# A change to a kernel

A Trainium2 kernel in raw Bass. Each change is traced through the code before it is run; then its result is given, and at the end why.

## The inputs

From the reference program:

~~~python
D_MODEL = 1024
BATCH = 1
SEQ = 1024
DEPTH = 2
DEC_BATCH = 8
DEC_SEQ = 8
PAST_LEN = 2048
PAGE_SIZE = 128
N_REC_LAYERS = (DEPTH + 1) // 2
N_ATT_LAYERS = DEPTH // 2
EPS = 1e-6
RET_HEADS = 4
RET_DK = 64
RET_DV = 128
RET_CHUNK = 128
LRU_WIDTH = 512
LRU_BLOCKS = 4
LRU_BLOCK = LRU_WIDTH // LRU_BLOCKS
CONV_WIDTH = 4
LRU_C = 8.0
REC_SPLITS = (RET_HEADS * RET_DK, 2 * RET_HEADS * RET_DK, 2 * RET_HEADS * RET_DK + RET_HEADS * RET_DV,
              2 * RET_HEADS * RET_DK + 2 * RET_HEADS * RET_DV,
              2 * RET_HEADS * RET_DK + 2 * RET_HEADS * RET_DV + LRU_WIDTH)
REC_IN = 2 * RET_HEADS * RET_DK + 2 * RET_HEADS * RET_DV + 2 * LRU_WIDTH
REC_OUT = RET_HEADS * RET_DV + LRU_WIDTH
ATT_HEADS = 16
ATT_DH = D_MODEL // ATT_HEADS
PATTERNS = ((128, 1), (512, 4), (2048, 16))
MAX_WINDOW = 2048
ATT_BLOCK = 128
D_FF = -(-8 * D_MODEL // (3 * 256)) * 256
kernel_name = "retnet_griffin_longnet_hybrid_step"
~~~

The reference program's inputs, by name, type and shape:

~~~text
x_prompt: float32 [1, 1024, 1024]
x_sample: float32 [8, 8, 1024]
state_ret: float32 [1, 8, 4, 64, 128]
state_lru: float32 [1, 8, 512]
state_conv: float32 [1, 8, 3, 512]
cache_k: float32 [1, 8, 2048, 16, 64]
cache_v: float32 [1, 8, 2048, 16, 64]
norm_mix: float32 [2, 1024]
norm_ffn: float32 [2, 1024]
w_in_rec: float32 [1, 1024, 2560]
w_out_rec: float32 [1, 1024, 1024]
ret_norm_g: float32 [1, 4, 128]
conv_w: float32 [1, 4, 512]
conv_b: float32 [1, 512]
w_rgate: float32 [1, 4, 128, 128]
b_rgate: float32 [1, 512]
w_igate: float32 [1, 4, 128, 128]
b_igate: float32 [1, 512]
lru_lambda: float32 [1, 512]
w_in_att: float32 [1, 1024, 3072]
w_out_att: float32 [1, 1024, 1024]
q_norm_g: float32 [1, 64]
k_norm_g: float32 [1, 64]
w_ffn_gate: float32 [2, 1024, 2816]
w_ffn_up: float32 [2, 1024, 2816]
w_ffn_down: float32 [2, 2816, 1024]
~~~

## The kernel

This version passes the check below. Parts that the changes do not touch are left out, as marked.

~~~python
from contextlib import ExitStack
import numpy as np
import concourse.bass as bass
from concourse import mybir
F32 = mybir.dt.float32
F32R = mybir.dt.float32r
ALU = mybir.AluOpType
ACT = mybir.ActivationFunctionType
AX = mybir.AxisListType
P = 128
D = 1024
KT = D // P
SEQ = 1024
QT = SEQ // P
DB, DS = 8, 8
NS = DB * DS
# ... lines 17 to 19 left out
RH, DK, DV = 4, 64, 128
# ... lines 21 to 25 left out
CW = 364
NCH = 3
TW = CW * NCH
S0 = SEQ
TE = SEQ + NS
NT = QT + 1
BW = 256
BE = KT * BW
RING = 3
# ... lines 35 to 100 left out
def build(nc, a):
# ... lines 102 to 106 left out
    def sem(name):
        return ctx.enter_context(nc.semaphore(name))
    TB = TW * 4
    TA = (TB + 31) // 32 * 32
    O_X, O_HH, O_HL = 0, KT * TB, 2 * KT * TB
    O_WH = 3 * KT * TB
    O_WL = O_WH + RING * BE * 4
    O_RAW = O_WL + RING * BE * 4
    O_C = O_RAW + BE * 4
    O_WORK = O_C + 2080
    X = at("x_res", O_X, [P, KT, TW])
    HHI = at("h_hi", O_HH, [P, KT, TW], F32R)
    HLO = at("h_lo", O_HL, [P, KT, TW], F32R)
    WHI = at("w_hi", O_WH, [P, RING, BE], F32R)
    WLO = at("w_lo", O_WL, [P, RING, BE], F32R)
    RAW = at("w_raw", O_RAW, [P, BE])
    ident = at("ident", O_C, [P, P])
# ... lines 124 to 130 left out
    XN = at("x_natural", O_HH, [P, NT, D])
    G_MIX, G_FFN = (0, 8), (16, 24)
    V_CW, V_CB, V_BR, V_BI, V_LAM, V_RG = 32, 48, 52, 56, 60, 64
    PS = ctx.enter_context(nc.psum_tensor("psum", [P, 8, 512], F32))
    def dram(name, shape):
        return nc.dram_tensor(name, shape, F32, kind="Internal").ap()
    parkx = dram("park_x", [P, KT * TW])
    qtok = dram("q_tok", [NT * P, D])
    met = sem("stages_met")
    raw_in, wh_done, wl_done = sem("raw_in"), sem("wh_done"), sem("wl_done")
# ... lines 141 to 144 left out
    def load_block(sp, n, src, wait=True):
        if wait:
            sp.wait_ge(wl_done, n)
        sp.dma_start(RAW[:, :].rearrange("p (k c) -> p k c", k=src.shape[1]), src).then_inc(raw_in, 16)
# ... lines 149 to 152 left out
    def split_hi(act, n, slot, first=False):
        if not first:
            last_tile, count = BLOCK_END[n - RING]
            act.wait_ge(last_tile, count)
        act.wait_ge(raw_in, n * 16 + 16)
        act.activation(WHI[:, slot, :], RAW[:, :], ACT.Copy).then_inc(wh_done, 1)
    def split_lo(dve, n, slot):
        dve.wait_ge(wh_done, n + 1)
        dve.tensor_tensor(WLO[:, slot, :], RAW[:, :], WHI[:, slot, :].bitcast(F32),
                          ALU.subtract).then_inc(wl_done, 1)
    def fm_tile(pe, bank, slot, kcols, before, hi, lo, done, used=None, ks=None):
# ... lines 164 to 189 left out
    prep_sem = {k: sem(k) for k in PREP}
    SPREAD = ((6, 0, 4), (7, 4, 4), (6, 8, 1))
    def prep_wait(eng, use, k, value):
        if k in ("diag", "spread", "spread_out"):
            use -= use > 2
        if k in ("sq_in", "sq_sum", "sums"):
            use -= 1
        eng.wait_ge(prep_sem[k], use * PREP[k] + value)
# ... lines 198 to 203 left out
    def prep_hi(act, q, g, k):
        act.activation(HHI[:, k, :], X[:, k, :], ACT.Copy, scale=vec[:, g + k:g + k + 1]).then_inc(prep_sem["hh_in"], 1)
    def prep_square(act, q, k):
        to, added = sq_buffer(q, k)
        if added:
            prep_wait(act, q, "sq_sum", added)
        act.activation(to[:, 0:TE], X[:, k, 0:TE], ACT.Square).then_inc(prep_sem["sq_in"], 1)
    def prep_root(act, q, fm=True):
        prep_wait(act, q, "rchain", 2)
# ... lines 213 to 215 left out
    def spread_out(act, q, parts):
        for part in parts:
            bank, t, n = part
            prep_wait(act, q, "spread", SPREAD.index(part) + 1)
            w = min(n * P, TW - t * P)
            act.activation(R[:, t * P:t * P + w], PS[:, bank, 0:w], ACT.Copy).then_inc(prep_sem["spread_out"], 1)
    def prep_low(dve, q, g, k):
        prep_wait(dve, q, "hh_in", k + 1)
        dve.scalar_tensor_tensor(HLO[:, k, :], X[:, k, :], vec[:, g + k:g + k + 1],
                                 HHI[:, k, :].bitcast(F32), ALU.mult, ALU.subtract).then_inc(prep_sem["hl_in"], 1)
    def prep_add(dve, q, k):
        total, new = sq_buffer(q, 0)[0], sq_buffer(q, k)[0]
        prep_wait(dve, q, "sq_in", k + 1)
        if k > 1:
            prep_wait(dve, q, "sq_sum", k - 1)
        dve.tensor_tensor(total[:, 0:TE], total[:, 0:TE], new[:, 0:TE], ALU.add).then_inc(prep_sem["sq_sum"], 1)
    def prep_chain(dve, q, fm=True):
        c = prep_sem["rchain"]
        prep_wait(dve, q, "sums", 1)
# ... lines 235 to 238 left out
        if fm:
            prep_wait(dve, q, "spread_out", 3)
    def prep_reciprocal(dve, q):
        prep_wait(dve, q, "rchain", 1)
        dve.reciprocal(RU[:, :, :], RM[:, :, :]).then_inc(prep_sem["rchain"], 1)
    def prep_inverse(dve, q, fm=True):
        c = prep_sem["rchain"]
        prep_wait(dve, q, "rroot", 1)
        dve.tensor_tensor(RN[:, :, :], rtok[:, :, :], rtok[:, :, :], ALU.mult).then_inc(c, 1)
        prep_wait(dve, q, "rchain", 3)
        dve.tensor_tensor(RN[:, :, :], RN[:, :, :], RM[:, :, :], ALU.mult).then_inc(c, 1)
        prep_wait(dve, q, "rchain", 4)
        dve.tensor_scalar(RN[:, :, :], RN[:, :, :], -0.5, 1.5, ALU.mult, ALU.add).then_inc(c, 1)
        prep_wait(dve, q, "rchain", 5)
        dve.tensor_tensor(rtok[:, :, :], rtok[:, :, :], RN[:, :, :], ALU.mult).then_inc(c, 1)
        prep_wait(dve, q, "rchain", 6)
        if fm:
            dve.tensor_tensor(DIA[:, :, :], ident[:, :].unsqueeze(1).to_broadcast([P, NT, P]),
                              rtok[:, :, 0:1].to_broadcast([P, NT, P]), ALU.mult).then_inc(prep_sem["diag"], 1)
    def prep_sums(pe, q):
        prep_wait(pe, q, "sq_sum", KT - 1)
# ... lines 260 to 263 left out
    def prep_spread(pe, q, parts):
        prep_wait(pe, q, "diag", 1)
        for bank, t0, m in parts:
            if t0 == KT:
                prep_wait(pe, q, "spread_out", 1)
            for t in range(t0, t0 + m):
                r0 = t * P - win(t)
                mm = pe.matmul(PS[:, bank, (t - t0) * P:(t - t0 + 1) * P - r0], ones[:, :], DIA[:, t, r0:P],
                               start=True, stop=True)
            mm.then_inc(prep_sem["spread"], 1)
    def prep_tile(pe, q, n):
        def first(k):
            prep_wait(pe, q, "hl_in", k + 1)
            if k == KT - 1:
                prep_sums(pe, q)
        def second(k):
            if k == 1:
                prep_spread(pe, q, SPREAD[:2])
            if k == 4:
                prep_spread(pe, q, SPREAD[2:])
        return (first, second)[n]
    ld, vt_done, xt_in, xt_v, x_sq, cst = (sem(x) for x in
                                           ("loaded", "vec_turned", "x_turned", "x_out_dve", "x_squares", "consts"))
    SSX = at("x_sumsq", O_WORK + TA + 288, [P, NT])
    JUNK = [at(f"x_junk{i}", O_WORK + (4 + i) * TA, [P, D]) for i in range(2)]
    def s1_pool(pool):
        pool.memset(SSX[:, :], float(D)).then_inc(cst, 1)
        r = 0
        for name, n in (("norm_mix", 16), ("norm_ffn", 16), ("conv_w", 16), ("conv_b", 4), ("b_rgate", 4),
                        ("b_igate", 4), ("lru_lambda", 4)):
            src = a[name]
            src = (src[0] if name == "conv_w" else src).rearrange("a (k p) -> (a k) p", p=P)
            pool.dma_start(vecr[r:r + n, :], src).then_inc(ld, 16)
            r += n
        pool.dma_start(vecr[r:r + RH, :], a["ret_norm_g"][0]).then_inc(ld, 16)
        for i, name in enumerate(("q_norm_g", "k_norm_g")):
            pool.dma_start(gqk[:, i, :], a[name].to_broadcast([P, DH])).then_inc(ld, 16)
        pool.dma_start(mask4[:, :], a["c_mask"]).then_inc(ld, 16)
        pool.memset(ones[:, :], 1.0).then_inc(cst, 1)
        pool.memset(X[:, :, TE:TW], 0.0).then_inc(cst, 1)
# ... lines 304 to 351 stand in the diff
        prep_reciprocal(dve, 0)
    q2 = 0
    fm_in, fm_out, tm_in, tm_out = (sem(x + "_in0") for x in
                                                   ("fm_in", "fm_out", "tm_in", "tm_out"))
    xpark = sem("x_parked_0")
    COL = (6, 8, 7, 9, 0, 1, 2, 3, 4, 5)
    N_FM = 6
    XF, YF = (0, 1, 4, 5), (2, 3, 6, 7)
    for j in range(N_FM):
        BLOCK_END[j] = (fm_in, 2 * j + 2)
# ... lines 362 to 364 left out
    def tm_part(pe, bank, slot, t, ks, before=None, used=None, cols=None):
        w, n = (win(t), P) if cols is None else cols
        for i, k in enumerate(ks):
            if before is not None:
                before(k)
            for x, (st, mv) in enumerate(((HHI, WHI), (HHI, WLO), (HLO, WHI))):
                mm = pe.matmul(PS[0:n, bank, 0:BW], st[:, k, w:w + n], mv[:, slot, k * BW:(k + 1) * BW],
# ... lines 372 to 405 left out
    GR, GI, AA, SA, YB = (at(f"lru_{x}", w + (2 + i) * TA, [P, TW]) for i, x in enumerate(("r", "i", "a", "sa", "y")))
# ... lines 407 to 409 left out
    VC = [at(f"ret_v{i}", w + o, [P, RH * DV]) for i, o in enumerate((18432, 22528, 20480))]
    GG = [at(f"gate_{i}", w + o, [P, BW]) for i, o in enumerate((18432, 20480))]
    GT = [at(f"gate_tanh{i}", w + o, [P, BW]) for i, o in enumerate((19456, 21504))]
# ... lines 413 to 422 left out
    SQH, MH, UH, NH, CH = (at("ret_norm_" + x, w + 34464 + 32 * i, [P, RH]) for i, x in enumerate(
# ... lines 424 to 429 left out
    NQS, SOB = 4 * DS, (3, 0)
    QDS = at("ret_qds", O_X + 26624, [P, 2, DB, NQS])
    l_ld, l_st, l_ct, l_d, l_a, l_out, l_rows, l_sp, l_z, g_in, g_out = (sem("lru_" + x) for x in (
        "consts_in", "start_turned", "start_out", "dve", "act", "rows_in", "stored", "softplus", "zero", "gates_in",
        "gates_out"))
    (r_cst, r_tab, r_kt, r_att, r_o, r_s, r_ktok, r_attr, r_qd, r_str, r_oo, r_so, r_sld, r_sq, r_ch, r_rt, r_rs, r_rm) = (
        sem("ret_" + x) for x in ("cst", "tables", "kt_in", "att_in", "o_in", "s_in", "ktok_rdy", "att_rdy", "qd_rdy",
                                  "state_rdy", "o_out", "stored", "sample_in", "squares", "chain", "root", "rtok_in",
                                  "rtok_out"))
    (s_kt, s_att, s_kts, s_dec, s_o, s_km, s_kv, s_up, s_ss) = (sem("smp_ret_" + x) for x in (
        "kt", "att", "kts", "decayed", "o", "km", "kv", "update", "stored"))
    m_u, m_in, o_tr, o_te, h_free, c_hh, c_lo = (sem("mix_" + x) for x in (
        "gate", "gated", "turned", "placed", "operand_used", "hi", "lo"))
    GC = (2.0 / np.pi) ** 0.5
# ... lines 444 to 456 stand in the diff
    an = {x: n + 1 for n, x in enumerate([x for x in A_ORDER if x[0] not in ("w", "ri")])}
    GSEQ = [(0, 0), (0, 1), (1, 0), (1, 1)] + [(b, t) for t in range(2, NT) for b in range(2)]
    NGU = len(GSEQ)
    def rec_pe(pe):
        def gates(j, c):
            if c == 0:
                pe.wait_ge(l_d, dn["c2", j])
# ... lines 464 to 467 left out
            for bank, wt in ((6, WR), (7, WI)):
                n = min(CW, TE - c * CW)
                pe.matmul(PS[:, bank, 0:n], wt[:, j, :], XC[j % 2][:, c * CW:c * CW + n],
                          start=True, stop=True).then_inc(g_in, 1)
        def starts():
            pe.wait_ge(l_ld, 64)
            prep_wait(pe, q2, "spread_out", 3)
            for j in range(4):
                pe.transpose(PS[:, 6, j * 24:(j + 1) * 24], CR[:, j * P:(j + 1) * P], ident[0:24, 0:24])
                mm = pe.transpose(PS[:, 6, 128 + j * DB:128 + (j + 1) * DB], HR[:, j * P:(j + 1) * P], ident[0:DB, 0:DB])
            mm.then_inc(l_st, 1)
        def ends():
            pe.wait_ge(l_d, dn["m", 3])
            for j in range(4):
                mm = pe.transpose(PS[0:NO, 7, j * P:(j + 1) * P], GO[:, j, :], ident[:, :])
# ... lines 483 to 494 stand in the diff
                    gates(*GATES_AT[f, k])
# ... lines 496 to 503 stand in the diff
                pe.wait_ge(fm_out, f - 1)
            fm_tile(pe, 3 * (f % 2), f // 2 % RING, col_tiles(f % 2), hook(f), HHI, HLO, fm_in)
        def first(c):
            cs = slice(c * P, (c + 1) * P)
            if c == 0:
                pe.wait_ge(fm_out, 2 * N_FM)
            else:
                pe.wait_ge(r_ktok, c)
                pe.wait_ge(r_attr, c)
            for g in range(2):
                mm = pe.transpose(PS[:, 0, g * P:(g + 1) * P], QK[2 + g][:, cs], ident[:, :])
# ... lines 515 to 520 left out
        def second(c):
# ... lines 522 to 531 left out
            for h in range(RH):
                for r0 in (0, P // 2):
                    rs = slice(r0, r0 + P // 2)
                    pe.matmul(o[h][rs], ATT[:, h % 2, h // 2, rs], VC[c % 3][:, h * DV:(h + 1) * DV],
                              start=(h < 2), stop=False, skip_group_check=True, tile_position=(0, r0))
# ... lines 537 to 555 left out
        for t in range(NT):
            if t == 0:
                pe.wait_ge(wl_done, 7)
# ... lines 559 to 561 left out
            if t == 0:
                pe.wait_ge(wl_done, 8)
            unit(2 * t + 1, 7, t)
            if t >= 1:
                first(t - 1)
            if t == 1:
                pe.matmul(PS[0:NS, 4, 0:2], ident[P - NS:P, P - NS:P], rtok[P - NS:P, QT, :], start=True,
                          stop=True).then_inc(r_rs, 1)
        def sample_first():
            pe.wait_ge(r_ktok, NCHK)
            pe.wait_ge(r_attr, NCHK)
            for g in range(2):
                mm = pe.transpose(PS[0:NS, 0, g * P:(g + 1) * P], QK[2 + g][:, S0:TE], ident[:, :])
            mm.then_inc(s_kt, 1)
            for h in range(RH):
                mm = pe.matmul(PS[0:NS, 1 + h % 2, (h // 2) * NS:(h // 2 + 1) * NS], QK[2 + h // 2][par(h), S0:TE],
                               QK[h // 2][par(h), S0:TE], start=True, stop=True)
            mm.then_inc(s_att, 1)
        def sample_out():
# ... lines 581 to 588 left out
            for y in range(4):
                for g in range(2):
                    for b in (y, 4 + y):
                        r0 = b // 4 * NQS
                        for e in range(2):
                            h = 2 * g + e
                            mm = pe.matmul(PS[r0:r0 + NQS, SOB[e], g * DV:(g + 1) * DV], QDS[par(h), g, b, :],
                                           S0S[par(h), b, g, :], start=False, stop=(y == 3), skip_group_check=True,
                                           tile_position=(DK * e, r0))
            mm.then_inc(s_o, 1)
        def sample_state(r):
# ... lines 600 to 602 left out
            for i in range(4):
                for h in range(RH):
                    c0 = ((i % 2) * 2 + h // 2) * DV
                    mm = pe.matmul(PS[par(h), 1 + i // 2, c0:c0 + DV], KM[:, i, h, :], VS[0:NS, h * DV:(h + 1) * DV],
                                   start=True, stop=True)
            mm.then_inc(s_kv, 1)
        def turn(u):
# ... lines 610 to 616 left out
            for i in range(2):
                mm = pe.transpose(PS[:, 4 + u % 2, i * P:i * P + n], GT[u % 2][0:n, i * P:(i + 1) * P], ident[0:n, 0:n])
            mm.then_inc(o_tr, 1)
        for u, (b, t) in enumerate(GSEQ):
            if u in (0, 2):
                pe.wait_ge(wl_done, 9 + b)
# ... lines 623 to 634 left out
        return turn
    v3 = lambda t: t.rearrange("p (c w) -> p c w", c=NCH)
    def tok_scale(t, half):
        if t < QT:
            return RHF[:, t:t + 1] if half else rtok[:, t, 0:1]
        return RSM[:, 1:2] if half else RSM[:, 0:1]
    def rec_act(act):
        act.wait_ge(xt_v, NT)
# ... lines 643 to 655 stand in the diff
        act.wait_ge(l_sp, 2)
        act.activation(SC[:, 2, :], SC[:, 1, :], ACT.Ln, bias=1.0).then_inc(l_sp, 1)
        act.wait_ge(l_z, 4)
# ... lines 659 to 665 stand in the diff
                if j >= 2:
                    act.wait_ge(l_d, dn["i", j - 2])
                w3 = vec[:, V_CW + 12 + j:V_CW + 13 + j]
                cb = vec[:, V_CB + j:V_CB + j + 1]
                act.activation(XC[s][:, 0:SEQ], XB[s][:, CONV - 1:CONV - 1 + SEQ], ACT.Identity, bias=cb, scale=w3)
                op = act.activation(XC[s][:, S0:TE], XB[s][:, CONV - 1 + S0:CONV - 1 + TE], ACT.Identity, bias=cb, scale=w3)
            elif x == "q":
                act.wait_ge(fm_out, YF[j] + 1)
                op = act.activation(GE[j][:, :], YB[:, :], ACT.Square, scale=0.044715 ** 0.5)
            elif x == "gt":
                act.wait_ge(l_d, dn["gi", j])
                op = act.activation(GE[j][:, :], GE[j][:, :], ACT.Tanh, scale=GC)
            elif x == "ri":
# ... lines 679 to 681 left out
                for c in range(NCH):
                    cs = slice(c * CW, (c + 1) * CW)
                    act.wait_ge(g_in, 2 * (3 * j + c) + 1)
                    act.activation(GR[:, cs], PS[:, 6, 0:CW], ACT.Tanh, bias=SC[:, 4, j:j + 1], scale=0.5).then_inc(g_out, 1)
                    act.wait_ge(g_in, 2 * (3 * j + c) + 2)
                    act.activation(GI[:, cs], PS[:, 7, 0:CW], ACT.Tanh, bias=SC[:, 5, j:j + 1], scale=0.5).then_inc(g_out, 1)
                continue
            elif x == "e":
                act.wait_ge(g_out, 6 * j + 6)
                op = act.activation(AA[:, :], GR[:, :], ACT.Exp, bias=SC[:, 1, j:j + 1], scale=SC[:, 1, j:j + 1])
            elif x == "t":
                act.wait_ge(l_a, an["e", j])
                op = act.activation(GR[:, :], GR[:, :], ACT.Tanh, bias=SC[:, 6, j:j + 1], scale=SC[:, 6, j:j + 1])
            elif x == "a":
# ... lines 696 to 701 left out
        def values(t, half):
# ... lines 703 to 708 left out
            elif t == QT:
                act.wait_ge(r_cst, 3)
            elif t >= 3:
                act.wait_ge(r_s, t - 2)
            act.activation(to[0:n, half * BW:(half + 1) * BW], PS[0:n, 6 + u % 2, 0:BW], ACT.Copy,
                           scale=tok_scale(t, False)).then_inc(tm_out, 1)
        def squares(c):
# ... lines 716 to 720 left out
            for h in range(RH):
                src = PS[0:n, 3 + h % 2 if c < QT else SOB[h % 2], (h // 2) * DV:(h // 2 + 1) * DV]
                op = act.activation(ON[0:n, c, h * DV:(h + 1) * DV], src, ACT.Square, accum_out=SQH[0:n, h:h + 1])
# ... lines 724 to 738 left out
        act.activation(RHF[:, :], rtok[:, :, 0], ACT.Copy, scale=0.5).then_inc(r_rm, 1)
        for t in range(NT):
# ... lines 741 to 748 left out
            if t == 1:
                act.wait_ge(r_rs, 1)
                act.activation(RSM[:, 0:1], PS[0:NS, 4, 0:1], ACT.Copy)
                act.activation(RSM[:, 1:2], PS[0:NS, 4, 0:1], ACT.Copy, scale=0.5).then_inc(r_rm, 1)
        split_hi(act, 9, 9 % RING)
        def gate(u):
            b, t = GSEQ[u]
            n = P if t < QT else NS
            src = PS[0:n, 6 + u % 2, 0:BW]
# ... lines 758 to 762 left out
            act.activation(GG[u % 2][0:n, :], src, ACT.Copy, scale=tok_scale(t, False))
            act.activation(GT[u % 2][0:n, :], src, ACT.Tanh, scale=tok_scale(t, True)).then_inc(tm_out, 1)
        def place(u):
            b, t = GSEQ[u]
            n, c0 = (P, t * P) if t < QT else (NS, S0)
# ... lines 768 to 770 left out
            for i in range(2):
                h = 2 * b + i
                op = act.activation(OTP[:, h, c0:c0 + n], PS[:, 4 + u % 2, i * P:i * P + n], ACT.Copy,
                                    scale=vec[:, V_RG + h:V_RG + h + 1])
            op.then_inc(o_te, 1)
        def high(i):
# ... lines 777 to 781 left out
            if k >= 4:
                op = act.activation(HHI[:, k, :], GE[k - 4][:, :], ACT.Copy, scale=0.5)
            else:
# ... lines 785 to 787 left out
                op = act.activation(HHI[:, k, :], OTP[:, k, :], ACT.Copy)
            op.then_inc(c_hh, 1)
        for u in range(NGU):
# ... lines 791 to 794 left out
            if u == 0:
# ... lines 796 to 798 left out
                act.activation(KTS[:, :, :].rearrange("p h k -> p (h k)"), PS[0:NS, 0, 0:RH * DK],
                               ACT.Copy).then_inc(s_kts, 1)
                root(NCHK - 1)
            if u == 8:
                split_hi(act, 10, 10 % RING)
# ... lines 804 to 811 left out
        place(NGU - 2)
        place(NGU - 1)
        for i in range(4, KT):
            high(i)
        split_hi(act, 11, 11 % RING)
        split_hi(act, 12, 12 % RING)
        act.wait_ge(s_ss, 64)
# ... lines 819 to 829 stand in the diff
        dve.tensor_tensor(SC[:, 7, :], SC[:, 3, :], SC[:, 2, :], ALU.add).then_inc(l_sp, 1)
        dve.tensor_scalar(SC[:, 4:6, :], vec[:, V_BR:V_BR + 8].rearrange("p (a b) -> p a b", a=2), 0.5, None, ALU.mult)
        dve.wait_ge(l_sp, 5)
        dve.tensor_scalar(SC[:, 1, :], SC[:, 7, :], -LRU_C / 2, None, ALU.mult)
        dve.tensor_scalar(SC[:, 6, :], SC[:, 7, :], LRU_C / 4, None, ALU.mult).then_inc(l_sp, 1)
        dve.wait_ge(l_z, 2)
        prep_wait(dve, q2, "spread_out", 3)
        def evac(f):
            dve.wait_ge(fm_in, f + 1)
# ... lines 839 to 843 left out
            elif f in YF:
                if f == YF[0]:
                    dve.wait_ge(xpark, 16)
                    prep_wait(dve, q2, "hh_in", KT)
# ... lines 848 to 850 left out
            b0 = 3 * (f % 2)
            dve.tensor_tensor(v3(to), PS[:, b0:b0 + 3, 0:CW], v3(R[:, :]), ALU.mult).then_inc(fm_out, 1)
        n = 0
        rows = lambda t: t[:, S0:TE].rearrange("p (b s) -> p b s", b=DB)
        for x, j in D_ORDER:
            s = j % 2
            if x == "ev":
                evac(j)
                continue
            if x == "w":
                split_lo(dve, j, j % RING)
# ... lines 862 to 868 left out
            a0, b0 = rows(AA)[:, :, 0], rows(GI)[:, :, 0]
            if x == "xs":
                if j == 0:
# ... lines 872 to 876 left out
                    prep_wait(dve, q2, "hh_in", KT)
                dve.wait_ge(fm_out, XF[j] + 1)
                dve.tensor_copy(XPS[:, s, :, CONV - 1:], XB[s][:, CONV - 1 + S0:CONV - 1 + TE].rearrange("p (b s) -> p b s", b=DB))
                op = dve.tensor_copy(XPS[:, s, :, 0:CONV - 1], CT[:, j, :].rearrange("p (b c) -> p b c", b=DB))
            elif x in ("c0", "c1", "c2"):
# ... lines 882 to 887 left out
            elif x == "gi":
                dve.wait_ge(l_a, an["q", j])
                op = dve.scalar_tensor_tensor(ge[:, :], ge[:, :], 1.0, YB[:, :], ALU.add, ALU.mult)
            elif x == "u":
                dve.wait_ge(l_a, an["t", j])
                op = dve.scalar_tensor_tensor(GR[:, :], AA[:, :], 1.0, GR[:, :], ALU.add, ALU.mult)
            elif x == "s":
                dve.wait_ge(l_a, an["a", j])
                op = dve.scalar_tensor_tensor(SA[:, :], AA[:, :], 1.0, GR[:, :], ALU.add, ALU.mult)
            elif x == "i":
                dve.wait_ge(g_out, 6 * j + 6)
                op = dve.scalar_tensor_tensor(GI[:, :], GI[:, :], 1.0, xc[:, :], ALU.add, ALU.mult)
            elif x == "b":
                dve.wait_ge(l_a, an["sq", j])
# ... lines 902 to 916 left out
            elif x == "g":
                dve.wait_ge(l_a, an["gt", j])
# ... lines 919 to 970 left out
        dve.wait_ge(fm_out, 2 * N_FM)
# ... lines 972 to 1003 left out
        def sample_state(r):
            dve.wait_ge(s_kv, r + 1)
            dve.wait_ge(s_o, 1)
            for h in range(RH):
                for i in range(2):
                    st = S0S[par(h), 4 * r + 2 * i:4 * r + 2 * i + 2, h // 2, :]
                    src = PS[par(h), 1 + i, :].rearrange("p (b g v) -> p b g v", b=2, g=2)[:, :, h // 2, :]
                    op = dve.scalar_tensor_tensor(st, st, gam[h] ** DS, src, ALU.mult, ALU.add)
            op.then_inc(s_up, 1)
        def low(i):
            k = KO[i]
            dve.wait_ge(c_hh, i + 1)
            if k >= 4:
                op = dve.scalar_tensor_tensor(HLO[:, k, :], GE[k - 4][:, :], 0.5, HHI[:, k, :].bitcast(F32), ALU.mult,
                                              ALU.subtract)
            else:
                op = dve.tensor_tensor(HLO[:, k, :], OTP[:, k, :], HHI[:, k, :].bitcast(F32), ALU.subtract)
            op.then_inc(c_lo, 1)
        decs = DECS[:, :, :].rearrange("p (g e) w -> p e g w", e=2)
        for u in range(NGU):
# ... lines 1024 to 1026 left out
            if u == 0:
# ... lines 1028 to 1031 left out
                for g in range(2):
                    for y in range(4):
                        op = dve.tensor_tensor(QDS[:, g, :, y * DS:(y + 1) * DS].rearrange("p (x y) q -> p x y q", y=4)[
                            :, :, y, :], by4(QK[g][:, S0:TE], y), by4(QD[:, g, P:P + NS], y), ALU.mult)
# ... lines 1036 to 1043 left out
            if u == 8:
                split_lo(dve, 10, 10 % RING)
# ... lines 1046 to 1052 left out
                scale(QT)
        for i in range(1, KT):
            low(i)
        split_lo(dve, 11, 11 % RING)
    def rec_pool(pool):
        for t, n in ((WR, "w_rgate"), (WI, "w_igate")):
            pool.dma_start(t[:, :, :], a[n][0].rearrange("n i j -> i n j")).then_inc(l_ld, 16)
        pool.dma_start(CR[:, :], a["state_conv"][0].rearrange("b c w -> (b c) w")).then_inc(l_ld, 16)
# ... lines 1061 to 1066 stand in the diff
        pool.wait_ge(xpark, 16)
        prep_wait(pool, q2, "hh_in", KT)
        prep_wait(pool, q2, "hl_in", KT)
        for t in XC:
            pool.memset(t[:, TE:TW], 0.0).then_inc(l_z, 1)
        pool.wait_ge(l_d, dn["m", 3])
        pool.wait_ge(l_st, 2)
        for t, c in ((DEC, "c_dec"), (DECS, "c_decs"), (QD, "c_qd")):
# ... lines 1075 to 1079 left out
        for name, r0, r1 in o:
# ... lines 1081 to 1083 left out
            pool.dma_start(dst, RO[r0:r1, :]).then_inc(l_rows, 16)
        pool.wait_ge(fm_out, 2 * N_FM)
# ... lines 1086 to 1100 left out
        pool.memset(OTP[:, :, TE:TW], 0.0).then_inc(r_cst, 1)
# ... lines 1102 to 1108 left out
    o_in, o_out, o_x = sem("out_tile_in"), sem("out_tile_done"), sem("x_back")
    o_k = sem("out_operand_used")
# ... lines 1111 to 1113 left out
    def out_act(act, layer, q, g, n0):
        d0 = layer * KT
        for j in range(N_OUT - 1):
            split_hi(act, n0 + j + RING, (n0 + j) % RING)
# ... lines 1118 to 1131 left out
        split_hi(act, n0 + N_OUT - 1 + RING, (n0 + N_OUT - 1) % RING)
        prep_root(act, q)
    def out_dve(dve, layer, q, g, n0, late=None):
        d0 = layer * KT
        dve.wait_ge(o_x, 16 * (layer + 1))
        def residual(t):
            dve.wait_ge(o_in, d0 + t + 1)
            x = X[:, t, :].rearrange("p (c w) -> p c w", c=NCH)
            b0 = 3 * (t % 2)
            dve.tensor_tensor(x, x, PS[:, b0:b0 + 3, 0:CW], ALU.add).then_inc(o_out, 1)
# ... lines 1142 to 1159 left out
    def out0_pe(pe, turn):
# ... lines 1161 to 1164 left out
        for j in range(N_OUT):
            pe.wait_ge(wl_done, B_OUT0 + j + 1)
# ... lines 1167 to 1185 left out
    def out0_pool(pool):
        pool.dma_start(X[:, :, :].rearrange("p k w -> p (k w)"), parkx).then_inc(o_x, 16)
# ... lines 1188 to 1201 left out
    def ffn(tag, n0, layer):
        q = 3 if layer else 1
        a_in, a_out, b_in, b_out, fch, fgh, gl_in = (sem(f"{x}_{tag}") for x in (
# ... lines 1205 to 1212 left out
        def pe_(pe):
            def up(nb, slots, xa, first=False):
                pe.wait_ge(wl_done, nb + 2)
# ... lines 1216 to 1227 left out
            def down(g, nb, slot, par, xa, turn=None):
                pe.wait_ge(wl_done, nb + 1)
# ... lines 1230 to 1245 left out
        def act_(act):
            def hidden(x, par, f):
# ... lines 1248 to 1250 left out
                act.activation(GH[:, par, f, :], TG[:, :], ACT.Copy).then_inc(fgh, 1)
# ... lines 1252 to 1270 left out
        def dve_(dve):
# ... lines 1272 to 1279 left out
            def product(x, xa):
                dve.wait_ge(b_in, xa + 1)
                dve.wait_ge(fch, x * 4 + 2)
                dve.tensor_tensor(v3(TG[:, :]), PS[:, 3:6, 0:CW], r3, ALU.mult).then_inc(fch, 1)
# ... lines 1284 to 1290 left out
            def residual(m, xa):
                dve.wait_ge((a_in, b_in)[m % 2], xa + m // 2 + 1)
                x = v3(X[:, m, :])
                b0 = 3 * (m % 2)
                dve.tensor_tensor(x, x, PS[:, b0:b0 + 3, 0:CW], ALU.add).then_inc((a_out, b_out)[m % 2], 1)
# ... lines 1296 to 1341 left out
    (v_in, v_out, v_st, v_sq, v_nrm, v_park) = (sem("qkv_" + x) for x in (
        "unit_in", "unit_out", "steps", "root", "normed", "parked"))
    v_dma = [sem(f"qkv_stored{i}") for i in range(2)]
# ... lines 1345 to 1354 left out
    def s8_pe(pe):
        def first(k):
            prep_wait(pe, q8, "hl_in", k + 1)
        for j in range(N_QKV):
            pe.wait_ge(wl_done, B_QKV + j + 1)
            for t in range(NT):
                u = j * NT + t
                if u == 0:
# ... lines 1363 to 1368 left out
                    for x in range(NB8P):
                        tm_part(pe, BANKS[x], B_QKV % RING, x, range(KT - 1, KT), first).then_inc(v_in, 1)
# ... lines 1371 to 1380 left out
    def s8_act(act):
        prep_root(act, q8, fm=False)
        prep_wait(act, q8, "rchain", 6)
# ... lines 1384 to 1386 left out
        for j in range(N_QKV):
            par = j % 2
            for t in range(NT):
# ... lines 1390 to 1393 left out
                act.activation(AB[:, par, t, :], PS[:, BANKS[u % NB8], 0:BW], ACT.Copy, scale=rtok[:, t, 0:1]).then_inc(v_out, 1)
# ... lines 1395 to 1428 left out
    def s8_pool(pool):
        pool.wait_ge(*ffn0_done(KT - 2))
        pool.wait_ge(*ffn0_done(KT - 1))
        pool.dma_start(parkx, X[:, :, :].rearrange("p k w -> p (k w)")).then_inc(v_park, 16)
# ... lines 1433 to 1503 left out
    DEN = at("att_den", w + 26976, [P, 8])
# ... lines 1505 to 1507 left out
    DNS = at("smp_den", w + 27104, [P, 1])
# ... lines 1509 to 1515 left out
    (a_s, a_red, a_p, a_rd, a_dg, a_o, a_rc, a_ox, q_hi, a_qk) = (sem("att_" + x) for x in (
        "scores_in", "scores_max", "probs", "rden", "diag", "out_in", "rden_out", "out_done", "q_or_k_hi", "qk_loaded"))
    t_in = [sem(f"att_turned{i}") for i in range(2)]
    t_out = [sem(f"att_taken{i}") for i in range(2)]
    a_vl = [sem(f"att_v_loaded{i}") for i in range(2)]
    a_bl = [sem(f"att_bias_loaded{i}") for i in range(2)]
    (b_ld, b_bs, b_qb, b_sc, b_red, b_mn, b_p, b_rd, b_vu, b_o4, b_oc, b_du, b_fin, b_vn) = (sem("smp_" + x) for x in (
        "rows_in", "bias_in", "q_blocks", "scores", "reduced", "min", "probs", "rden", "v_used", "weighed", "summed",
        "twice", "placed", "v_new_in"))
    b_tile = [sem(f"smp_tile_in{u}") for u in range(8)]
    a_hi, a_lo = sem("att_split_hi"), sem("att_split_lo")
# ... lines 1527 to 1569 left out
    def cache_load(sp):
        src = {x: a[x][0].rearrange("b (a r) h d -> a b r (h d)", r=16) for x in ("cache_k", "cache_v")}
        sp.wait_ge(v_park, 16)
        for j in range(20 * DB):
# ... lines 1574 to 1582 left out
            if t < 8:
                sp.dma_start(TILE[j % 8][:, :], src[name][:, b, t, :]).then_inc(b_tile[j % 8], 16)
            else:
                for x in range(4):
                    sp.dma_start(TILE[j % 8][32 * x:32 * x + 32, :],
                                 src[name][P - 32:P, b, t + 2 * x, :]).then_inc(b_tile[j % 8], 16)
# ... lines 1589 to 1595 left out
    def out1_hi(act, k):
        act.activation(AH[:, k, :], OX[:, k, :], ACT.Copy).then_inc(a_hi, 1)
# ... lines 1598 to 1600 left out
    def s9_pe(pe):
        def scores(n):
            p, qb = divmod(n, QT)
            W = (qb + 1) * P
# ... lines 1605 to 1727 left out
    def s9_act(act):
        def take(n, i):
# ... lines 1730 to 1733 left out
            if what in ("qs", "ks"):
                act.activation((QTS, KTN)[what == "ks"][:, :, :].rearrange("p a w -> p (a w)"), bank,
                               ACT.Copy).then_inc(t_out[g % 2], 1)
            elif what == "k":
                act.activation(SKT[:, x % 2, 4 * c:4 * c + 4, :].rearrange("p a w -> p (a w)"), bank,
                               ACT.Copy).then_inc(t_out[g % 2], 1)
            elif what == "qk":
                t = (QH, KH)[c // 2][x % 2]
                act.activation(t[:, (c % 2) * 512:(c % 2 + 1) * 512], bank, ACT.Copy).then_inc(q_hi, 1)
            else:
                for e in range(2):
                    r = slice(e * DH, (e + 1) * DH)
                    dst = OX[r, :, S0 + 4 * x * DS:S0 + (4 * x + 4) * DS].rearrange("p k (b q) -> p b k q", q=DS)
                    src = bank[r, :].rearrange("p (b k e q) -> p b k e q", b=4, e=2, q=DS)[:, :, :, e, :]
                    op = act.activation(dst, src, ACT.Copy)
                op.then_inc(t_out[g % 2], 1)
        def probs(n, e):
            W = (n % QT + 1) * P
            k = 2 * (n % 4) + e
            act.wait_ge(a_red, 2 * n + e + 1)
            act.activation(SX[n % 2][:, e, 0:W], SX[n % 2][:, e, 0:W], ACT.Exp, bias=NBM[:, k:k + 1], scale=-1.0,
                           accum_out=DEN[:, k:k + 1]).then_inc(a_p, 1)
        act.wait_ge(v_park, 16)
        for n in SLOTS:
# ... lines 1758 to 1761 left out
            if s == 6:
                act.wait_ge(b_mn, b + 1)
                act.activation(SS[:, :], SS[:, :], ACT.Exp, bias=NMN[:, 0:1], scale=-1.0,
                               accum_out=DNS[:, 0:1]).then_inc(b_p, 1)
# ... lines 1766 to 1777 left out
            if 2 <= n:
                act.wait_ge(a_o, n - 1)
                act.activation(RS[:, n % 2, :], PS[:, 6, P:2 * P], ACT.Copy).then_inc(a_rc, 1)
            if n == NSLOT - LEAD + 1:
                act.wait_ge(b_oc, DB)
                for e in range(2):
                    act.activation(ODUP[:, :, e, :], OALL[:, :].rearrange("p (b d) -> p b d", b=DB),
                                   ACT.Copy).then_inc(b_du, 1)
            if n == NSLOT - 3:
                split_hi(act, B_OUT1, B_OUT1 % RING)
    def s9_dve(dve):
# ... lines 1789 to 1825 left out
        for n in SLOTS:
            b, s = sample_slot(n)
            units = turns(n)
            if 0 <= n < NSLOT:
                W = (n % QT + 1) * P
# ... lines 1831 to 1833 left out
                for e in range(2):
                    k = 2 * (n % 4) + e
                    src = PS[:, 2 * e:2 * e + 2, :].rearrange("p a w -> p (a w)")[:, 0:W]
# ... lines 1837 to 1858 left out
            if s == 5:
                dve.wait_ge(b_red, 6 * b + 6)
                dve.tensor_reduce(NMN[:, :], NM6[:, :], AX.X, ALU.min).then_inc(b_mn, 1)
# ... lines 1862 to 1874 left out
    def s9_pool(pool):
# ... lines 1876 to 1902 left out
        pool.memset(OX[:, :, TE:TW], 0.0).then_inc(b_qb, 1)
# ... lines 1904 to 1914 left out
        for n in range(NSLOT):
# ... lines 1916 to 1938 left out
            if n == NSLOT - 3:
                pool.wait_ge(b_vu, 10 * DB)
                pool.dma_start(X[:, :, :].rearrange("p k w -> p (k w)"), parkx).then_inc(o_x, 16)
# ... lines 1942 to 1947 left out
    def out1_pe(pe):
        def split(k):
            pe.wait_ge(a_lo, k + 1)
        for j in range(N_OUT):
            pe.wait_ge(wl_done, B_OUT1 + j + 1)
# ... lines 1953 to 1974 left out
    y_st = sem("y_stored")
    y_in = [sem(f"y_turned{i}") for i in range(2)]
    y_out = [sem(f"y_taken{i}") for i in range(2)]
# ... lines 1978 to 1987 left out
    def y_turn(pe, m):
        pe.wait_ge(*ffn1_done(m))
        for part, (bank, tiles) in enumerate(y_parts(m)):
# ... lines 1991 to 1993 left out
            for n, (k, x) in enumerate(tiles):
                rows_, c0 = (P, x * P) if x < QT else (NS, S0)
# ... lines 1996 to 2105 left out
~~~

## The check

Each version is built for the chip and then run in the instruction-level simulator with its race detector on. The run must end, and the outputs must be finite and agree with the reference within bounds. A version can fail by a data race, a semaphore race, a deadlock, NaN or inf, wrong values, a read of memory that it has not written, or a refusal by the build. The simulator fills memory that was never written with NaN and refuses most reads of bytes that still belong to an earlier tile.

## Change 1, to the kernel above

~~~diff
--- before.py
+++ after.py
@@ -304,48 +304,68 @@
     N_LD = 11
     x_in = [sem(f"x_in{i}") for i in range(5)]
     vt_out = sem("vec_out")
+    XT = (QT, 0, 1, 2, 3, 4, 5, 6, 7)
+    N_BOTH = 2
+    xt_a = sem("x_out_act")
     def s1_pe(pe):
-        for t in range(NT):
-            pe.wait_ge(x_in[t // 2], 16 if t >= 2 else 32)
-            if t >= 3:
-                pe.wait_ge(xt_v, t - 2)
+        for n, t in enumerate(XT):
+            if n < 2:
+                pe.wait_ge(x_in[QT // 2], 32)
+            pe.wait_ge(x_in[t // 2], 16 if t < QT else 32)
+            if n >= 3:
+                pe.wait_ge(xt_v, n - 2)
             r0 = 0 if t < QT else P - NS
             for k in range(KT):
-                mm = pe.transpose(PS[:, 2 * (t % 3) + k // 4, (k % 4) * P:(k % 4) * P + P - r0],
+                mm = pe.transpose(PS[:, 2 * (n % 3) + k // 4, (k % 4) * P:(k % 4) * P + P - r0],
                                   XN[r0:P, t, k * P:(k + 1) * P], ident[r0:P, r0:P])
-            mm.then_inc(xt_in, 1)
-            if t == 5:
+                if k == 3 or k == KT - 1:
+                    mm.then_inc(xt_in, 1)
+            if n == 6:
                 pe.wait_ge(ld, 16 * N_LD)
                 pe.transpose(PS[:, 7, 0:NV], vecr[0:NV, :], ident[0:NV, 0:NV]).then_inc(vt_done, 1)
-    def x_tile(t):
+        for k in range(KT):
+            pe.transpose(PS[:, 6, (k % 4) * P:(k % 4 + 1) * P], XN[:, 0, k * P:(k + 1) * P], ident[:, :])
+    def x_tile(n, k0, k1):
+        t = XT[n]
         r0 = 0 if t < QT else P - NS
         c0 = t * P if t < QT else S0
-        src = PS[:, 2 * (t % 3):2 * (t % 3) + 2, :].rearrange("p a (k c) -> p (a k) c", c=P)
-        return X[:, :, c0:c0 + P - r0], src[:, :, 0:P - r0]
+        src = PS[:, 2 * (n % 3):2 * (n % 3) + 2, :].rearrange("p a (k c) -> p (a k) c", c=P)
+        return X[:, k0:k1, c0:c0 + P - r0], src[:, k0:k1, 0:P - r0]
+    def x_square(act, n):
+        t = XT[n]
+        r0 = 0 if t < QT else P - NS
+        if n >= 2:
+            act.wait_ge(x_sq, n - 1)
+        act.activation(JUNK[n % 2][r0:P, :], XN[r0:P, t, :], ACT.Square, accum_out=SSX[r0:P, t:t + 1]).then_inc(x_sq, 1)
     def s1_act(act):
-        act.dma_start(ident[:, :], a["c_ident"]).then_inc(x_in[0], 16)
+        act.dma_start(ident[:, :], a["c_ident"]).then_inc(x_in[QT // 2], 16)
         x = a["x_prompt"][0].rearrange("(t p) c -> p t c", p=P)
+        act.dma_start(XN[P - NS:P, QT, :], a["x_sample"].rearrange("b s c -> (b s) c")).then_inc(x_in[QT // 2], 16)
         for t in range(0, QT, 2):
             act.dma_start(XN[:, t:t + 2, :], x[:, t:t + 2, :]).then_inc(x_in[t // 2], 16)
-        act.dma_start(XN[P - NS:P, QT, :], a["x_sample"].rearrange("b s c -> (b s) c")).then_inc(x_in[QT // 2], 16)
         act.wait_ge(cst, 1)
-        for t in range(NT):
-            r0 = 0 if t < QT else P - NS
-            act.wait_ge(x_in[t // 2], 16 if t >= 2 else 32)
-            if t >= 2:
-                act.wait_ge(x_sq, t - 1)
-            act.activation(JUNK[t % 2][r0:P, :], XN[r0:P, t, :], ACT.Square, accum_out=SSX[r0:P, t:t + 1]).then_inc(x_sq, 1)
-            if t == 3:
+        for n, t in enumerate(XT[:NT - N_BOTH]):
+            act.wait_ge(x_in[t // 2], 16 if t < QT else 32)
+            x_square(act, n)
+            if n == 2:
                 split_hi(act, 0, 0, first=True)
+        act.wait_ge(x_in[XT[-1] // 2], 16)
+        for n in range(NT - N_BOTH, NT):
+            act.wait_ge(xt_in, 2 * n + 2)
+            o, i = x_tile(n, KT // 2, KT)
+            act.activation(o, i, ACT.Copy).then_inc(xt_a, 1)
     def s1_dve(dve):
-        for t in range(NT):
-            dve.wait_ge(xt_in, t + 1)
-            o, i = x_tile(t)
+        for n in range(NT):
+            both = n >= NT - N_BOTH
+            dve.wait_ge(xt_in, 2 * n + (1 if both else 2))
+            o, i = x_tile(n, 0, KT // 2 if both else KT)
             dve.tensor_copy(o, i).then_inc(xt_v, 1)
-            if t == 5:
+            if n == 3:
                 split_lo(dve, 0, 0)
+            if n == 6:
                 dve.wait_ge(vt_done, 1)
                 dve.tensor_copy(vec[:, :], PS[:, 7, 0:NV]).then_inc(vt_out, 1)
+    def x_mean(dve):
         dve.wait_ge(x_sq, NT)
         dve.tensor_scalar(RM[:, :, :], SSX[:, :].unsqueeze(2).to_broadcast([P, NT, 2]), 1.0 / D, EPS,
                           ALU.mult, ALU.add).then_inc(prep_sem["rchain"], 1)
@@ -444,13 +464,13 @@
     def steps(text):
         return [(x, int(j)) for x, j in (p.split(".") for p in text.split())]
     D_ORDER = steps("""
-        ev.0 xs.0 c0.0 c1.0 c2.0 ev.1 i.0 xs.1 ev.2 u.0 c0.1 gx.0 c1.1 c2.1 s.0 w.3 b.0 gi.0 b0.0 b1.0
+        ev.0 xs.0 c0.0 c1.0 c2.0 w.2 ev.1 i.0 xs.1 ev.2 u.0 c0.1 gx.0 c1.1 c2.1 s.0 w.3 b.0 gi.0 b0.0 b1.0
         b2.0 gx.1 g.0 ev.3 h.0 ev.4 xs.2 go.0 w.4 c0.2 gi.1 ev.5 m.0 c1.2 i.1 xs.3 u.1 g.1 c2.2 s.1
         ev.6 b.1 gi.2 b0.1 b1.1 b2.1 h.1 go.1 c0.3 c1.3 w.5 gx.2 g.2 c2.3 i.2 ev.7 u.2 m.1 s.2 ev.8
         b.2 b0.2 b1.2 b2.2 h.2 go.2 m.2 w.6 i.3 gi.3 u.3 ev.9 gx.3 s.3 g.3 b.3 b0.3 b1.3 w.7 b2.3
         h.3 go.3 m.3 ev.10 ro.0 ev.11 w.8""")
     A_ORDER = steps("""
-        x.0 x.1 ri.0 e.0 t.0 q.0 w.3 a.0 sq.0 gt.0 q.1 w.4 x.2 ri.1 e.1 gt.1 t.1 a.1 w.5 sq.1
+        x.0 w.2 x.1 ri.0 e.0 t.0 q.0 w.3 a.0 sq.0 gt.0 q.1 w.4 x.2 ri.1 e.1 gt.1 t.1 a.1 w.5 sq.1
         q.2 gt.2 x.3 ri.2 e.2 t.2 q.3 a.2 sq.2 w.6 ri.3 e.3 t.3 gt.3 a.3 sq.3 w.7 w.8""")
     GATES_AT = {(2, 1): (0, 0), (2, 3): (0, 1), (2, 7): (0, 2), (4, 0): (1, 0), (5, 5): (1, 1), (6, 0): (1, 2), (7, 2): (2, 0), (7, 7): (2, 1), (8, 3): (2, 2), (9, 1): (3, 0), (9, 7): (3, 1), (10, 1): (3, 2)}
     dn = {x: n + 1 for n, x in enumerate([x for x in D_ORDER if x[0] not in ("ev", "w", "ro")])}
@@ -483,12 +503,6 @@
             mm.then_inc(l_st, 1)
         def hook(f):
             def at_k(k):
-                if f == 0:
-                    prep_wait(pe, q2, "hl_in", k + 1)
-                    if k == 3:
-                        prep_spread(pe, q2, SPREAD[:2])
-                    if k == KT - 1:
-                        prep_spread(pe, q2, SPREAD[2:])
                 if f == 1 and k == 3:
                     starts()
                 if (f, k) in GATES_AT:
@@ -496,8 +510,31 @@
                 if f == 11 and k == 4:
                     ends()
             return at_k
+        def first_tile():
+            order = [("hh", 0)]
+            for k in range(KT):
+                order += [("hh", k + 1)] * (k + 1 < KT) + [("hl", k), ("lh", k)]
+            pe.wait_ge(wh_done, 1)
+            for n, (kind, k) in enumerate(order):
+                if kind == "hh":
+                    prep_wait(pe, q2, "hh_in", k + 1)
+                elif kind == "hl":
+                    prep_wait(pe, q2, "hl_in", k + 1)
+                    if k == 5:
+                        prep_spread(pe, q2, SPREAD[:2])
+                    if k == KT - 1:
+                        prep_spread(pe, q2, SPREAD[2:])
+                elif k == 0:
+                    pe.wait_ge(wl_done, 1)
+                st, mv = {"hh": (WHI, HHI), "hl": (WHI, HLO), "lh": (WLO, HHI)}[kind]
+                for c in range(NCH):
+                    w = min(CW, TE - c * CW)
+                    mm = pe.matmul(PS[:, c, 0:w], st[:, 0, k * BW:k * BW + P], mv[:, k, c * CW:c * CW + w],
+                                   start=(n == 0), stop=(n == len(order) - 1))
+            mm.then_inc(fm_in, 1)
         pe.wait_ge(cst, 3)
-        for f in range(2 * N_FM):
+        first_tile()
+        for f in range(1, 2 * N_FM):
             if f % 2 == 0:
                 pe.wait_ge(wl_done, f // 2 + 1)
             if f >= 2:
@@ -643,13 +680,15 @@
         act.wait_ge(vt_out, 1)
         act.wait_ge(cst, 3)
         for k in range(KT):
-            if k == 2:
+            if k == KT // 2:
                 prep_root(act, 0, fm=False)
+                act.wait_ge(xt_a, N_BOTH)
             prep_hi(act, q2, G_MIX[0], k)
+            if k < N_BOTH:
+                x_square(act, NT - N_BOTH + k)
         spread_out(act, q2, SPREAD[:2])
         split_hi(act, 1, 1, first=True)
         spread_out(act, q2, SPREAD[2:])
-        split_hi(act, 2, 2, first=True)
         act.activation(SC[:, 0, :], vec[:, V_LAM:V_LAM + 4], ACT.Abs).then_inc(l_sp, 1)
         act.wait_ge(l_sp, 1)
         act.activation(SC[:, 1, :], SC[:, 0, :], ACT.Exp, scale=-1.0).then_inc(l_sp, 1)
@@ -659,7 +698,7 @@
         for x, j in A_ORDER:
             s = j % 2
             if x == "w":
-                split_hi(act, j, j % RING)
+                split_hi(act, j, j % RING, first=j < RING)
                 continue
             if x == "x":
                 act.wait_ge(fm_out, XF[j] + 1)
@@ -819,11 +858,12 @@
     def rec_dve(dve):
         dve.wait_ge(cst, 3)
         for k in range(KT):
-            if k == 3:
+            if k == 2:
+                x_mean(dve)
+            if k == 4:
                 prep_inverse(dve, 0)
             prep_low(dve, q2, G_MIX[0], k)
         split_lo(dve, 1, 1)
-        split_lo(dve, 2, 2)
         dve.wait_ge(l_sp, 3)
         dve.tensor_scalar(SC[:, 3, :], vec[:, V_LAM:V_LAM + 4], -1.0, 0.0, ALU.mult, ALU.max).then_inc(l_sp, 1)
         dve.wait_ge(l_sp, 4)
@@ -1061,6 +1101,7 @@
         pool.dma_start(HR[:, :], a["state_lru"][0]).then_inc(l_ld, 16)
         pool.wait_ge(cst, 3)
         pool.wait_ge(xt_v, NT)
+        pool.wait_ge(xt_a, N_BOTH)
         pool.dma_start(parkx, X[:, :, :].rearrange("p k w -> p (k w)")).then_inc(xpark, 16)
         for t in XB:
             pool.memset(t[:, 0:CONV - 1], 0.0).then_inc(l_z, 1)
~~~

### Trace

1. Hunks in order.
   - Stage 1: tile order `XT`; `xt_in` raised twice per tile; eight extra transposes into PSUM bank 6; the last two tile copies shared by VectorE and ScalarE (new semaphore `xt_a`); `x_in` counts; two squares deferred; `x_mean` split out.
   - Orders: `w.2` enters `D_ORDER` and `A_ORDER`.
   - `hook`: the f == 0 branch goes.
   - `first_tile`: tile 0 in its own order, banks 0 to 2, with spreads in banks 6 and 7.
   - `rec_act`: root at k == 4, wait on `xt_a`, squares after k = 0 and 1, block 2 split moved.
   - `split_hi(..., first=j < RING)`.
   - `rec_dve`: `x_mean` at k == 2, inverse at k == 4, block 2 split moved.
   - `rec_pool`: wait on `xt_a`.

2. Input counts. `x_in[4]` receives `ident` and the sample rows, 16 each, and is waited on for 32. `x_in[0..3]` receive one DMA each and are waited on for 16. Each wait needs the full total, so partial completions of two DMAs cannot satisfy it. PE with n = 0 has t = 8, n = 1 has t = 0 with ident covered; the last is t = 7 on `x_in[3]`. The deferred squares read t = 6 and 7, both under `act.wait_ge(x_in[XT[-1] // 2], 16)`. This closes.

3. Tile counts. Per tile, k = 3 and k = 7 raise `xt_in`. VectorE waits 2 at n = 0, 8 at n = 3, 14 at n = 6, then 15 and 17. ScalarE waits 16 and 18. PE reuses a bank pair at n = 3 after `xt_v` 1, at n = 8 after `xt_v` 6, whose tile n = 5 was copied whole by VectorE. Each count matches its use.

4. Does the split copy collide in a PSUM bank? n = 7 uses banks 2 and 3: VectorE reads k 0 to 3 in bank 2, ScalarE reads k 4 to 7 in bank 3. n = 8 uses bank 4 for VectorE and bank 5 for ScalarE, and VectorE's count 17 only concerns bank 4 while PE fills bank 5. No same-bank pair arises.

5. Who writes X before it is read? `rec_act` begins with `act.wait_ge(xt_v, NT)`, covering all of k 0 to 3. At k == 4 comes `act.wait_ge(xt_a, N_BOTH)`, covering the ScalarE half. VectorE's `prep_low` for k = 4 waits `hh_in` 5, after that. Pool waits both `xt_v` 9 and `xt_a` 2 before parking X. Ordered.

6. The added transposes: `pe.transpose(PS[:, 6, (k % 4) * P:(k % 4 + 1) * P], XN[:, 0, k * P:(k + 1) * P], ident[:, :])`, k = 0 to 7. XN tile 0 was loaded, since n = 1 waited on `x_in[0]`; bank 6 is outside the banks 0 to 5 of the tiles and bank 7 of `vecr`. Writing bank 6 twice is TensorE after TensorE, and the Trainium skill (PSUM) states matmul writes land in issue order. The later spread into bank 6 is also TensorE. The writing side is sound.

7. What of their read side? `XN = at("x_natural", O_HH, [P, NT, D])` and `HHI = at("h_hi", O_HH, ...)` share a start. TB = 1092 * 4 = 4368 bytes, so HHI[:, 0, :] spans bytes 0 to 4367 from O_HH; XN[:, 0, :] spans 0 to 4095. So `prep_hi` for k = 0 overwrites exactly what the extra transposes read.

8. Is ScalarE held until they end? None of the eight has a `then_inc`. They follow n = 8 in the PE stream, whose last signal is `xt_in` = 18, raised before them. ScalarE's last waits before `prep_hi(0)`: `xt_in` 16 and 18, then `xt_v` 9, `vt_out` 1, `cst` 3. `xt_v` 9 rests on `xt_in` 17; `vt_out` on `vt_done`, raised at n == 6; `cst` is Pool's. No wait rests on any PE instruction issued after the n = 8 tile. The next PE signals, such as `fm_in`, come after `hh_in`, so they cannot help. The Trainium skill (architecture overview) says engines run in parallel and are ordered only through semaphores. ScalarE writing HHI[:, 0, :] is therefore unordered with PE reading XN[:, 0, :]: a write-after-read race. Their results go unused, so no value is damaged, but the accesses conflict.

9. Could timing hide it? After `xt_in` 18 ScalarE has a half-tile copy, then waits for VectorE, while PE runs eight fp32 transposes. No line bounds one against the other, so hiding would be a matter of schedule only.

10. Deferred squares and HHI. Square n = 7 reads XN tile 6, bytes 24576 to 28671, in HHI k = 5 and 6; n = 8 reads tile 7, bytes 28672 to 32767, in k = 6 and 7. They follow `prep_hi` 0 and 1, which end at byte 8735. Before k = 5, ScalarE passes `prep_root`'s `rchain` 2, behind `x_mean`'s `x_sq` 9. That orders them by semaphore. XN tile 8 reaches 36863, past O_HL (34944), into HLO k = 0; square n = 0 ended before square n = 2 (`x_sq` 1), and `hh_in` 1 comes later. Closed.

11. Is there a cycle around `x_mean`? VectorE at k == 2 waits for nine squares; ScalarE issues the last two after k = 0 and 1, needing only `x_sq`. ScalarE at k == 4 waits for `rchain` 2, which VectorE raises in its k == 2 step. VectorE's inverse at k == 4 waits `rroot`, issued by ScalarE before `prep_hi(4)`. It unwinds.

12. `first_tile`. The order has 24 entries: hh0, hh1, hl0, lh0, up to hl7, lh7. start is set at n == 0 once for each of banks 0, 1, 2; stop at n = 23. Those banks were drained before `xt_v` 9, which precedes `hh_in` 1. At hl5 the spread waits `diag`, issued before `prep_low(4)`; at hl7 the last spread waits `spread_out` 1, issued by ScalarE after all `prep_hi`. Different banks leave the open groups' bits alone. `wh_done` 1 and `wl_done` 1 guard slot 0.

13. Block 2. ScalarE's `w.2` follows `x.0`, VectorE's follows `c2.0`; f = 4 needs `wl_done` 3. VectorE reaches `ev.1` after `w.2`, and ScalarE's `x.0` needs only `ev.0`. Slot 2 is first used, so skipping the tile wait fits. `an` and `dn` skip "w". No cycle shows.

14. Weighing: counts, banks and step order close. The one open place is step 8, the unsignalled reads of XN tile 0 against ScalarE's write of HHI block 0, early in the run. A race detector is expected to report it before any output exists, so a data race is forecast.

Verdict before the run: it fails with a data race (chance of passing: 9 in 100).

### Result

The version failed with a data race.

~~~text
RaceCondition: Single-core race (core 0)
WRITE(h_hi_50) without proper synchronization with prior op READ(x_natural_62) which is PE instruction #74, but this WRITE is only synchronized with PE instructions through #73.
Prior Instruction I-937 :  PE Matmult out=[dt.float32@psum_set+3072:[[4096, 128], [1, 128]]] in=[dt.float32@ident_55_set:[[128, 128], [1, 128]], dt.float32@x_natural_62_set:[[9216, 128], [1, 128]]] start_tensor_calc=True stop_tensor_calc=True is_transpose=True tile_size=(128, 128) tile_position=(0, 0) 
Current Instruction I-22206 : ACT Activation wait:S[consts]>=3 out=[dt.float32r@h_hi_50_set:[[8736, 128], [1, 1092]]] in=[dt.float32@x_res_49_set:[[8736, 128], [1, 1092]], 0, dt.float32@vec_cols_58_set:[[68, 128], [1, 1]], 0] func=ActivationFunctionType.Copy  update:S[hh_in]++1
~~~

## Trying a fix

Step 8 found this. PE #74, out at `psum_set+3072` (bank 6), is the first extra transpose, reading `x_natural_62`; the WRITE of `h_hi_50` is `prep_hi` for k = 0, synchronized through #73. Reading the constant `ident` instead removes the overlap without a new wait.

~~~diff
--- before.py
+++ after.py
@@ -325,5 +325,5 @@
                 pe.transpose(PS[:, 7, 0:NV], vecr[0:NV, :], ident[0:NV, 0:NV]).then_inc(vt_done, 1)
         for k in range(KT):
-            pe.transpose(PS[:, 6, (k % 4) * P:(k % 4 + 1) * P], XN[:, 0, k * P:(k + 1) * P], ident[:, :])
+            pe.transpose(PS[:, 6, (k % 4) * P:(k % 4 + 1) * P], ident[:, :], ident[:, :])
     def x_tile(n, k0, k1):
         t = XT[n]
~~~

All eight transposes remain, but their operands are `ident`, loaded before n = 0 and kept outside HHI. Their bank 6 results are unused and overwritten by TensorE's later spread. No count or space total changes. The remaining risk is a second fault hidden by the early race, in the new tile order, deferred squares or block 2 order; the printed counts close, so passing is likely. Chance of passing: 88 in 100.

The patched version passed the check.

The passing run confirms that the `ident` operand closes the reported race, and the check finds no second fault behind it; the patched version was not run on a chip. It cures the fault: the unordered read is gone, and no wait, count or buffer changes. It gives up only the read of `XN` tile 0 by transposes whose results are unused. Dropping the eight transposes, or raising a semaphore on the last one and having ScalarE wait for it before `prep_hi` for k = 0, would also remove the race; neither was run.

## Why change 1 failed

An engine's write must be ordered after another engine's earlier read of the same bytes. The Trainium skill (architecture overview) says that only semaphores order engines, and the message applies that rule. In the first kernel the aliasing was the same, but `xt_in` covered every transpose of `XN`, and ScalarE's `act.wait_ge(xt_v, NT)` rested on it.

On a chip the results would likely stand: nothing printed reads bank 6 before the spread overwrites it with `start=True`.

The trace in hindsight. The forecast before the failing run was right. Steps 7 and 8 decided it, and they hold: one gives the overlap in bytes, the other the missing signal.

Step 9's doubt, whether timing could hide the conflict, is settled by the checker, which judges by semaphores. Step 13's finding of no cycle for `w.2` rested partly on left-out wait lines; the patched version keeps the same orders and passes. It also keeps the bank 6 writes of step 6 and the deferred squares of step 10, so the check accepts them.

To carry over. When a change adds instructions after the last signal of an engine's stage, even ones whose results are discarded, check whether another tensor at the same address is written next, and which wait covers those added reads.
